# Two-layer modulated network of RWKV, local attention, HGRN and feed-forward paths

A Trainium2 kernel in Tile, and a series of changes to it. Each change is traced through the code, then its result is given.

Each of two layers runs `mix` (RWKV, two attentions and HGRN on shared projections), then `wout`, then `ffn`, on 384 tokens. Weight units are loaded by the sync queue into `ws` and split into an F32R high part `wh` and low part `wl`. TensorE forms high×high, high×low and low×high into the PSUM pools `pm`, `pr` and `pd`. `merge` interleaves generators by a build-time clock: each resumed step adds its yielded cost times its rate, so the clock fixes code order. Tile derives slots and semaphores from that order, while an `Arena` places the scratch buffers from a dry run with `Nil`.

## The inputs

The reference program's inputs, by name, type and shape:

~~~text
x_prompt: float32 [1, 128, 1024]
x_sample: float32 [1, 256, 1024]
cache_nat_kv: float32 [1, 2, 2, 128, 4, 64]
cache_swa_kv: float32 [1, 2, 2, 128, 2, 64]
state_rwkv: float32 [1, 2, 2, 4, 64, 64]
state_hgrn: float32 [1, 2, 2, 4, 64, 64]
c: float32 [1, 1024]
c_ctx: float32 [1024]
norm_g: float32 [2, 4, 1024]
mod_w: float32 [2, 1024, 6144]
mod_b: float32 [2, 6144]
w_in: float32 [2, 1024, 3712]
w_out: float32 [2, 1024, 1024]
rw_mu_rkv: float32 [2, 2, 3, 256]
rw_mu_lora: float32 [2, 2, 2, 64]
rw_w0: float32 [2, 2, 256]
rw_w2: float32 [2, 2, 64, 256]
rw_a0: float32 [2, 2, 256]
rw_a2: float32 [2, 2, 64, 256]
rw_g2: float32 [2, 128, 256]
rw_kk: float32 [2, 256]
rw_ka: float32 [2, 256]
rw_rk: float32 [2, 4, 64]
rw_lnx_w: float32 [2, 256]
rw_lnx_b: float32 [2, 256]
nat_rpb: float32 [2, 4, 15, 31]
hg_lb_logits: float32 [2, 2, 256]
hg_norm: float32 [2, 256]
swa_sink: float32 [2, 4]
ffn_w1: float32 [2, 1024, 4096]
ffn_w2: float32 [2, 4096, 1024]
~~~

## The kernel

This version passes the check below. Parts that the changes do not touch are left out, as marked.

~~~python
from contextlib import ExitStack
import numpy as np
import concourse.bacc as bacc
import concourse.bass as bass
import concourse.tile as tile
from concourse import mybir
from concourse.bass_utils import run_bass_kernel_spmd
F32 = mybir.dt.float32
F32R = mybir.dt.float32r
U8 = mybir.dt.uint8
AF = mybir.ActivationFunctionType
ALU = mybir.AluOpType
AX = mybir.AxisListType
PSUM = bass.MemoryType.PSUM
DRAM = bass.MemoryType.DRAM
L = 2
D = 1024
T = 384
DECAY = 0.6065306597126334
NEG = -1e30
LEVELS = (64, 32, 16, 8, 4, 2, 1)
MASKS = (8, 4, 2, 1, 0)
P_MU, P_ML, P_W0, P_A0, P_KK, P_KA, P_RK, P_LW, P_LB, P_HN, P_HL, P_SK = (
    0, 12, 14, 18, 22, 24, 26, 28, 30, 32, 34, 42)
NP_ = 46
C_ID, C_BO, C_MK, C_ROT, C_COS, C_SIN, C_RS, C_HS, C_SG = (
    0, 128, 256, 384, 512, 768, 1024, 1408, 1792)
NC_ = 1793
# ... lines 29 to 62 left out
def _heads(base, hs):
    return np.concatenate([np.arange(base + 64 * h, base + 64 * h + 64) for h in hs])
def _win_units():
    ar = np.arange
    units = [ar(n, n + 128) for n in range(0, 1920, 128)]
    units += [_heads(3200, (0, 2)), _heads(3200, (1, 3)), ar(3456, 3584), ar(3584, 3712), ar(1920, 2048), ar(2048, 2176)]
    units += [np.concatenate([_heads(2688, (h,)), _heads(2944, (h,))]) for h in range(4)]
    units += [ar(n, n + 128) for n in (2176, 2304, 2432, 2560)]
    return units
U_R, U_NQ, U_NV, U_SQ, U_SKV, U_HQ, U_F, U_HI, U_HG = 0, 9, 13, 15, 17, 19, 21, 25, 27
def _pack_win(w):
    out = np.empty((29, 128, 1024), np.float32)
    wk = w.reshape(8, 128, -1)
    for n, c in enumerate(_win_units()):
        out[n] = wk[:, :, c].transpose(1, 0, 2).reshape(128, 1024)
    return out
# ... lines 79 to 93 left out
def _pack_bias(rpb):
# ... lines 95 to 98 left out
    dc = np.clip((k % 64)[None, :] - (q % 64)[:, None], -15, 15) + 15
    ws = np.clip(q % 64 - 8, 0, 48)[:, None]
    ok = ((k % 64)[None, :] >= ws) & ((k % 64)[None, :] < ws + 16)
    for h in range(4):
        b = np.where(ok, rpb[h][dr, dc], np.float32(NEG))
        out[:, h, :, :256] = b.reshape(2, 128, 256).transpose(1, 0, 2)
    return out
def host_inputs(**inp):
    a = {k: np.asarray(v) for k, v in inp.items()}
    c, m, win = _constants()
    d = {
        "x": np.concatenate([a["x_prompt"][0], a["x_sample"][0]], 0),
        "cc": np.stack([a["c_ctx"].reshape(8, 128).T, a["c"][0].reshape(8, 128).T], 2).reshape(128, 16),
        "cst": c, "lvm": m.reshape(128, -1), "swm": win,
        "modw": a["mod_w"],
        "gmb": np.concatenate([a["norm_g"].reshape(L, 32, 128), a["mod_b"].reshape(L, 48, 128)], 1).transpose(2, 0, 1),
        "win": np.stack([_pack_win(a["w_in"][l]) for l in range(L)]),
        "wout": a["w_out"],
        "w1": a["ffn_w1"].reshape(L, 8, 128, 32, 128).transpose(0, 3, 2, 1, 4).reshape(L, 32, 128, 1024),
        "w2": a["ffn_w2"],
        "prm": np.stack([_pack_params(a, l) for l in range(L)]),
        "lora": np.concatenate([
            np.concatenate([a["rw_w2"], a["rw_a2"]], 2).transpose(0, 2, 1, 3).reshape(L, 128, 512),
# ... lines 122 to 128 left out
SHAPES = {
    "x": (T, D), "cc": (128, 16), "cst": (128, NC_), "lvm": (128, len(MASKS) * 128), "swm": (128, 2, 384),
    "modw": (L, D, 6 * D), "gmb": (128, L, 80),
    "win": (L, 29, 128, 1024), "wout": (L, D, D), "w1": (L, 32, 128, 1024), "w2": (L, 4 * D, D),
    "prm": (L, 128, NP_), "lora": (L, 128, 768), "nbias": (L, 128, 4, 2, 384),
    "cnat": (L, 2, 128, 256), "cswa": (L, 2, 128, 128),
    "srw": (L, 2, 4, 64, 64), "shg": (L, 2, 4, 64, 64),
}
OUTS = {
    "y": (T, D), "nat": (L, 2, 128, 256), "swa": (L, 2, 128, 128),
    "rwo": (L, 2, 4, 64, 64), "hgo": (L, 2, 4, 64, 64),
}
MIX = (5120, 12544, 15584)
P = {'wq': [8, 1, 4], 'hp': (0, 400), 'np': 3, 'we': 1, 'dp': [], 'ka': 0, 'kk': [], 'pw': '', 'lm': 'VVP', 'ld': 'VP', 'mf': 12, 'pq': [0], 'na': 2, 'nb': 2, 'pe': 'VAVA', 'xw': 4, 'fo': 28, 'wt': 4, 'xs': 2, 'mo': (60, 40), 'mr': (7.5, 7.5), 'rw': (1.4, 1.4), 'ao': (80, 100), 'ar': (1.7, 1.4), 'so': (120, 120), 'sr': (1.4, 1.7), 'ho': (0, 0), 'hr': (0.8, 0.9), 'hl': (4, 4), 'lv': (2.0, 2.0), 'ul': (1, 1), 'rw0': 1.4, 'ao0': 80, 'ar0': 1.7, 'so0': 100, 'sr0': 1.4, 'ho0': 0, 'hr0': 0.9, 'hl0': 6, 'lv0': 4.0, 'ul0': 2, 'rw1': 1.4, 'ao1': 100, 'ar1': 1.7, 'so1': 120, 'sr1': 1.7, 'ho1': 0, 'hr1': 0.9, 'hl1': 4, 'lv1': 2.0, 'ul1': 3}
def par(name, l):
    return P.get(f"{name}{l}", P[name][l])
class Nil:
    calls = 0
    part = 0
    def __getattr__(self, name):
        return self
    def __getitem__(self, i):
        return self
    def __call__(self, *a, **k):
        Nil.calls += 1
        return self
    def __enter__(self):
        return self
    def __exit__(self, *a):
        return False
class Arena:
    def __init__(self, tiles, widths, places=None):
        self.tiles, self.widths, self.places, self.items = tiles, widths, places, []
        self.cut = None
    def get(self, cols, top=False):
        cols = (cols + 31) // 32 * 32
        n = len(self.items)
        self.items.append([Nil.calls, None, cols, Nil.part, top])
        return Buf(self, n, *(self.places[n] if self.places else (0, 0)))
    def place(self):
        it = np.array([i[:4] for i in self.items])
        top = [i[4] for i in self.items]
        ends = np.cumsum(self.widths)
        starts = ends - self.widths
        life = it[:, 1] - it[:, 0]
        best, out = None, None
        for key in (-it[:, 2] * life, -it[:, 2], -life, it[:, 0], -it[:, 2] * np.sqrt(life)):
            for cap in (1000, 300, 100, 30, 0):
                cost, at = self.attempt(it, top, starts, ends, np.argsort(key, kind="stable"), cap)
                if at is not None and (best is None or cost < best):
                    best, out = cost, at
        if out is None:
            raise MemoryError(f"{sum(self.widths)} columns are too few")
        self.cost = best
        k = np.searchsorted(ends, out, side="right")
        return [(int(i), int(o - starts[i])) for i, o in zip(k, out)]
    def attempt(self, it, top, starts, ends, order, cap):
        at, done, cost = np.zeros(len(it), int), [], 0.0
        for n in order:
            a, b, c, part = it[n]
            d = np.array(done, int)
            lo, hi = at[d], at[d] + it[d, 2]
            far = np.maximum(it[d, 0] - b, a - it[d, 1])
            far = np.where((it[d, 3] != part) & (far > 0), far / P["xs"], far)
            cand = np.unique(np.concatenate([starts, ends - c, hi, lo - c]))
            k = np.minimum(np.searchsorted(ends, cand, side="right"), len(ends) - 1)
            if self.cut is not None and b > self.cut:
                cand, k = cand[k > 0], k[k > 0]
            cand = cand[(cand >= starts[k]) & (cand + c <= ends[k]) & (cand >= 0)]
            if not len(cand):
                return None, None
            if len(d):
                meet = (cand[:, None] < hi) & (cand[:, None] + c > lo)
                gap = np.where(meet, np.minimum(far, cap + 1), cap + 1).min(1)
            else:
# ... lines 204 to 207 left out
            at[n] = fit[-1] if top[n] else fit[0]
            done.append(n)
            if len(d):
                m = (at[n] < hi) & (at[n] + c > lo)
                cost += np.exp(-far[m] / 60.0).sum()
        return cost, at
class Buf:
    def __init__(self, arena, n, tile, lo):
        self.arena, self.n, self.tile, self.lo = arena, n, arena.tiles[tile], lo
    def free(self):
        self.arena.items[self.n][1] = Nil.calls
    def ap(self, *dims):
        n = int(np.prod(dims))
        t = self.tile[:, self.lo:self.lo + n]
        if len(dims) == 1:
            return t
        names = "abcde"[:len(dims)]
        kw = {n_: d for n_, d in zip(names[1:], dims[1:])}
        return t.rearrange(f"p ({' '.join(names)}) -> p {' '.join(names)}", **kw)
class Builder:
    def __init__(self, nc, tc, pools, io, dbg=None, places=None):
        self.places, self.arenas = places, []
        self.nc, self.tc, self.io, self.dbg = nc, tc, io, dbg
        self.pools = pools
        self.nunit = 0
        self.ready = []
        self.xs, self.xw, self.ntail = P['xw'], 4, 4
        self.wsets = {n: [(pools[n], n)] for n in ("ws", "wh", "wl")}
        self.turn = {n: 0 for n in self.wsets}
        self.low = (nc.vector, nc.vector, nc.gpsimd)
        self.phase, self.side = None, ExitStack()
    def pm(self):
        return self.pools["pm"].tile([128, 512], F32, name="pm", tag="pm")
    def pr(self):
        return self.pools["pr"].tile([128, 512], F32, name="pr", tag="pr")
    def pd(self):
        return self.pools["pd"].tile([128, 512], F32, name="pd", tag="pd")
    def pw(self, which):
        return self.pm() if self.win_left or str(which) not in P["pw"] else self.pd()
    def sums(self, kinds):
        self.kinds = kinds
        a = [self.bank(k) for k in kinds]
        return [a[0:2], a[2:4], a[4:6]]
    def bank(self, kind):
        return {"r": self.pr, "m": self.pm, "d": self.pd}[kind]()
    def tt(self, out, a, b, op=ALU.mult, eng=None):
        (eng or self.nc.vector).tensor_tensor(out, a, b, op=op)
    def stt(self, out, a, s, b, op0=ALU.mult, op1=ALU.mult):
        self.nc.vector.scalar_tensor_tensor(out, a, s, b, op0=op0, op1=op1)
    def ts(self, out, a, s1, s2=None, op0=ALU.mult, op1=ALU.bypass, eng=None):
        (eng or self.nc.vector).tensor_scalar(out, a, s1, s2, op0=op0, op1=op1)
    def act(self, out, a, fn, **kw):
        self.nc.scalar.activation(out, a, fn, **kw)
    def cp(self, out, a):
        self.nc.scalar.copy(out, a)
    def mm(self, out, l, r, start=True, stop=True):
        self.nc.tensor.matmul(out, l, r, start=start, stop=stop)
    def tr(self, out, a, k=128):
        self.nc.tensor.transpose(out, a, self.ident[:k, :k])
    def sigmoid_(self, e):
        self.act(e, e, AF.Ln, bias=1.0)
        self.act(e, e, AF.Exp, scale=-1.0)
    def split(self, h, l, x, l_eng=None):
        self.cp(h, x)
        self.tt(l, x, h.bitcast(F32), ALU.subtract, l_eng)
    def tap(self, name, ap, shape):
        if self.dbg is not None:
            d = self.nc.dram_tensor("dbg_" + name, shape, F32, kind="ExternalOutput").ap()
            self.nc.sync.dma_start(d, ap)
            self.dbg.append("dbg_" + name)
    def slot(self, name, dt):
        turns = self.wsets[name]
        pool, tag = turns[self.turn[name] % len(turns)]
        self.turn[name] += 1
        return pool.tile([128, 1024], dt, name=tag, tag=tag)
    def unit(self, src):
        if self.ready:
            return self.ready.pop(0)
        st = self.slot("ws", F32)
        self.nc.sync.dma_start(st, src)
        h, lo = self.slot("wh", F32R), self.slot("wl", F32R)
        self.nunit += 1
        self.split(h, lo, st, self.low[self.nunit % len(self.low)])
        return h, lo
    def prepare(self, srcs):
        assert not self.ready
        self.ready = [u for u in [self.unit(src) for src in srcs]]
    def close(self):
        if self.phase is not None:
            self.phase.close()
        self.phase = None
        self.static_slots()
    def static_slots(self):
        for n in self.wsets:
            self.wsets[n] = [(self.pools[n], n)]
    def pool(self, name, bufs, side="left"):
        return (self.phase if side == "left" else self.side).enter_context(
            self.tc.tile_pool(name=name, bufs=bufs, side=side, reuse_waits="tile"))
    def arena(self, tiles, widths):
        n = len(self.arenas)
        self.arenas.append(Arena(tiles, widths, self.places[n] if self.places else None))
        return self.arenas[-1]
    def open_mix(self):
        self.close()
        self.side.close()
        self.phase = ExitStack()
        tiles = [self.pool(f"m{i}", 1, "left" if i else "right").tile([128, w], F32, name=f"mix{i}") for i, w in enumerate(MIX)]
        self.mixing = self.arena(tiles, MIX)
        self.low = [{"V": self.nc.vector, "P": self.nc.gpsimd}[x] for x in P["lm"]]
        self.fl = lambda cols, hold=False: self.mixing.get(cols)
        self.rw = lambda cols, hold=False: self.mixing.get(cols, True)
    def open_x(self):
        if self.arenas:
            self.mixing.cut = Nil.calls
        self.side.close()
        a = self.pool("dx", 1, "right")
        self.x = [a.tile([128, D], F32, name=f"x{t}") for t in range(3)]
        self.gate = a.tile([128, 2, D], F32, name="gate")
    def open_dense(self):
        self.close()
        self.phase = ExitStack()
        self.low = [{"V": self.nc.vector, "P": self.nc.gpsimd}[x] for x in P["ld"]]
        n = MIX[1] - 4 * 4 * T
        a = self.pool("da", 1)
        self.fy = self.pool("db", 1)
        self.tmp = self.arena([a.tile([128, n], F32, name="tmp")], [n]).get
        p = self.pools
        for n, k, order in (("ws", self.xs, (0, 1)), ("wh", self.xw, (0, 1, 1)), ("wl", self.xw, (0, 1, 1))):
            q = self.pool("d" + n, k)
            self.wsets[n] = [((p[n], n), (q, "d" + n))[o] for o in order]
    def setup(self):
        nc, io, p = self.nc, self.io, self.pools
        nc.scalar.preload_act_table_set("natural_log_exp_and_others")
        c1 = p["c1"]
        cc = c1.tile([128, 8, 2], F32, name="cc")
        nc.sync.dma_start(cc, io["cc"].rearrange("p (k s) -> p k s", s=2))
        self.cst = cst = c1.tile([128, NC_], F32, name="cst")
        nc.scalar.dma_start(cst[:, 0:128], io["cst"][:, 0:128])
        self.ident = cst[:, C_ID:C_ID + 128]
        self.bo = cst[:, C_BO:C_BO + 128]
        self.eps = c1.tile([128, 3], F32, name="eps")
        nc.vector.memset(self.eps[:, 0:1], 1e-6)
        nc.vector.memset(self.eps[:, 1:2], 64e-5)
        st = c1.tile([128, 8, 32], F32, name="cstat")
        nc.gpsimd.memset(st, 0.0)
        e = c1.tile([128, 8, 2], F32, name="silu")
        self.act(e, cc, AF.Exp, scale=-1.0)
        self.sigmoid_(e)
        self.tt(st[:, :, 0:2], e, cc)
        self.cstat = st
        self.rows = [c1.tile([128, 512], F32, name=f"rows{i}") for i in range(2)]
        self.gmb = c1.tile([128, L, 80], F32, name="gmb")
# ... lines 360 to 362 left out
    def start(self):
        nc = self.nc
        self.load_x()
        acc = self.sums("rrrmmm")
        def out(q):
            for t in range(3):
                self.norm_out(t, q, acc[t][q], self.mods[0, 1], self.mods[0, 0], self.h)
        a = self.mod_sums(0, 1, 0)
        for t in range(3):
            self.norm_in(t, self.x[t], acc[t])
        b = self.mod_sums(0, 0, 0)
        self.mod_turn(0, 1, 0, a)
        a = self.mod_sums(0, 1, 1)
        self.mod_turn(0, 0, 0, b)
        self.low = [nc.vector]
        b = self.mod_sums(0, 0, 1)
        out(0)
        self.mod_turn(0, 1, 1, a)
        self.mod_turn(0, 0, 1, b)
        out(1)
        self.lvm = self.pools["c1"].tile([128, len(MASKS), 128], U8, name="lvm")
        b = self.tmp(len(MASKS) * 128)
        late = self.mods[0, 0][:, 0, 7:8]
        for dst, src in ((self.cst[:, 128:NC_], self.io["cst"][:, 128:NC_]), (b.ap(len(MASKS) * 128), self.io["lvm"])):
            nc.gpsimd.tensor_copy(dst[:, 0:1], late)
            nc.scalar.dma_start(dst, src)
        nc.gpsimd.tensor_copy(self.lvm, b.ap(len(MASKS), 128))
        b.free()
    def layer_params(self, l):
        nc, io, p = self.nc, self.io, self.pools
        self.prm = p["prm"].tile([128, NP_], F32, name="prm", tag="prm")
        nc.scalar.dma_start(self.prm, io["prm"][l])
        self.lora = p["prm"].tile([128, 768], F32, name="lora", tag="lora")
        nc.scalar.dma_start(self.lora, io["lora"][l])
        self.neg = p["prm"].tile([128, 32], F32, name="neg", tag="neg")
        self.ts(self.neg[:, 0:22], self.prm[:, P_MU:P_MU + 22], -1.0)
        self.ts(self.neg[:, 22:24], self.prm[:, P_KA:P_KA + 2], -1.0, 1.0, ALU.mult, ALU.add)
        return self.prm
    def mod_chunk(self, l, ch):
        for hf in range(2):
            yield from self.mod_half(l, ch, hf)
    def mod_half(self, l, ch, hf):
        ps = self.mod_sums(l, ch, hf)
        yield 1.9
        self.mod_turn(l, ch, hf, ps)
        yield 0.9
# ... lines 409 to 434 left out
    def mod_tile(self, l, ch):
        return self.pools["c1"].tile([128, 2, 8], F32, name=f"mod{l}{ch}")
    def mod_bias(self, l, ch):
        return self.gmb[:, l, 32 + ch * 8:40 + ch * 8].unsqueeze(1).broadcast_to([128, 2, 8])
    def mod_gain(self, l, ch, ks):
        if ch % 3:
            g = self.mods[l, ch][:, :, ks]
            gain = self.gmb[:, l, {1: 0, 2: 8, 4: 16, 5: 24}[ch]:][:, ks].unsqueeze(1).broadcast_to([128, 2, ks.stop - ks.start])
            if ch in (1, 4):
                self.stt(g, g, 1.0, gain, ALU.add, ALU.mult)
            else:
                self.tt(g, g, gain)
    def mod_done(self, l, ch):
        if ch in (2, 5):
            ps = self.pd()
            self.tr(ps[0:16, 0:128], self.mods[l, ch].rearrange("p s k -> p (s k)"))
            r = self.pools["mt"].tile([16, 128], F32, name="grow", tag="grow")
            self.cp(r, ps[0:16, 0:128])
            self.gates[l, ch] = self.pools["dram"].tile([16, 128], F32, name="gates", tag="gates")
            self.nc.gpsimd.dma_start(self.gates[l, ch], r)
    def spread_gate(self, l, ch):
        d = self.gates[l, ch].rearrange("(s k) n -> s (k n)", s=2)
        for st in range(2):
            self.nc.sync.dma_start(self.gate[:, st], d[st:st + 1].broadcast_to([128, 1024]))
    def rstd(self, out, ss, scale, eps):
        self.act(out, ss, AF.Ln, scale=scale, bias=self.eps[:, eps:eps + 1])
        self.act(out, out, AF.Exp, scale=-0.5)
    def prenorm(self, t, xt, G, M, h):
        ps = [self.bank(k) for k in self.kinds[2 * t:2 * t + 2]]
        self.norm_in(t, xt, ps)
        for q in range(2):
            self.norm_out(t, q, ps[q], G, M, h)
    def norm_in(self, t, xt, ps):
# ... lines 468 to 473 left out
        for k in range(8):
            self.tr(ps[k // 4][:, k % 4 * 128:k % 4 * 128 + 128], n[:, k * 128:k * 128 + 128])
        nb.free()
        sb.free()
    def norm_out(self, t, q, ps, G, M, h):
        st = 0 if t == 0 else 1
        hb = self.tmp(512)
        h32 = hb.ap(4, 128)
        for j in range(4):
            k = q * 4 + j
            c = slice(j * 128, j * 128 + 128)
            if P["pe"][j] == "A":
                self.act(h32[:, j], ps[:, c], AF.Identity, scale=G[:, st, k:k + 1], bias=M[:, st, k:k + 1])
            else:
                self.ts(h32[:, j], ps[:, c], G[:, st, k:k + 1], M[:, st, k:k + 1], ALU.mult, ALU.add)
        sl = (slice(None), slice(q * 4, q * 4 + 4), slice(t * 128, t * 128 + 128))
        self.split(h[0][sl], h[1][sl], h32, self.nc.gpsimd if q in P["pq"] else None)
        hb.free()
    def postnorm(self, t, xt, acc, gate):
# ... lines 493 to 495 left out
        u = ub.ap(1024)
        st = 0 if t == 0 else 1
        for hf in range(2):
            self.act(u[:, hf * 512:hf * 512 + 512], acc[hf], AF.Square, accum_out=s[:, hf:hf + 1])
        self.tt(s[:, 2:3], s[:, 0:1], s[:, 1:2], ALU.add)
        self.rstd(s[:, 3:4], s[:, 2:3], 1.0 / D, 0)
        for hf in (1, 0):
            sl = slice(hf * 512, hf * 512 + 512)
            self.stt(u[:, sl], acc[hf], s[:, 3:4], gate[:, st, sl])
            self.tt(xt[:, sl], xt[:, sl], u[:, sl], ALU.add, self.nc.gpsimd if hf else None)
        ub.free()
        sb.free()
    def h_pair(self):
        p = self.pools["h"]
        return (p.tile([128, 8, T], F32R, name="hh", tag="hh"), p.tile([128, 8, T], F32R, name="hl", tag="hl"))
    def fm(self, src, h):
        wh, wl = self.unit(src)
        ps = self.pd()
        o = ps[:, 0:T]
        for k in range(8):
            c = slice(k * 128, k * 128 + 128)
            self.mm(o, wh[:, c], h[0][:, k], k == 0, False)
            self.mm(o, wh[:, c], h[1][:, k], False, False)
            self.mm(o, wl[:, c], h[0][:, k], False, k == 7)
        return o
    def fm_first(self, srcs, h, halves=False):
        w = [self.unit(src) for src in srcs]
        ps = [self.pd(), self.pd()]
        order = ([(slice(0, T), range(4)), (slice(0, T), range(4, 8))] if halves else
                 [(slice(0, 256), range(8)), (slice(256, T), range(8))])
        for c, ks in order:
            for (wh, wl), o in zip(w, ps):
                for k in ks:
                    f = slice(k * 128, k * 128 + 128)
                    self.mm(o[:, c], wh[:, f], h[0][:, k, c], k == 0, False)
                    self.mm(o[:, c], wh[:, f], h[1][:, k, c], False, False)
                    self.mm(o[:, c], wl[:, f], h[0][:, k, c], False, k == 7)
        return [o[:, 0:T] for o in ps]
    def win(self, l, n, h):
        o = self.fm(self.io["win"][l, n], h)
        self.win_done()
        return o
    def tm(self, l, n, h, out):
        o = self.win(l, n, h)
        b = self.fl(T)
        f = b.ap(T)
        self.cp(f, o)
        ps = self.pm()[:, 0:T]
        for t in range(3):
            self.tr(ps[:, t * 128:t * 128 + 128], f[:, t * 128:t * 128 + 128])
        self.cp(out, ps.rearrange("q (t n) -> q t n", t=3))
        b.free()
    def rows_product(self, acc, yh, yl, w, first, last, tiles=(0, 1, 2)):
        wh, wl = w
        for t in tiles:
            tk = slice(t * 128, t * 128 + 128)
            for y, ws in ((yh, (wh, wl)), (yl, (wh,))):
                for wi in ws:
                    for hf in range(2):
                        self.mm(acc[t][hf], y[:, tk], wi[:, hf * 512:hf * 512 + 512],
                                first and y is yh and wi is wh, last and y is yl)
    def rwkv_in(self, l, h):
        self.raw = [self.rw(3 * T, True), self.rw(3 * T, True), self.rw(2 * T, True)]
        first = dict(zip((7, 8), self.fm_first([self.io["win"][l, U_R + n] for n in (7, 8)], h, l == 0)))
        for n in (7, 8, 0, 2, 4, 1, 3, 5):
            if n in first:
                o = first[n]
                self.win_done()
            else:
                o = self.win(l, U_R + n, h)
            dst = self.raw[n % 2].ap(3, T)[:, n // 2] if n < 6 else self.raw[2].ap(2, T)[:, n - 7]
            self.cp(dst, o)
            yield 3.9
        o = self.win(l, U_R + 6, h)
        self.gsb = self.rw(T, True)
        g = self.gsb.ap(T)
        self.act(g, o, AF.Exp, scale=-1.0)
        self.sigmoid_(g)
        yield 3.9
    def rwkv(self, l):
        nc, io, prm, neg = self.nc, self.io, self.prm, self.neg
        lora = self.lora
        wal = []
        for d in range(2):
            x = self.raw[2].ap(2, T)[:, d]
            db = self.rw(T + 1)
            dd = db.ap(T + 1)
            self.tt(dd[:, 1:T], x[:, 0:T - 1], x[:, 1:T], ALU.subtract)
            wb = self.rw(T, True)
            w = wb.ap(T)
            ml = P_ML + d
            if d == 0:
                self.ts(dd[:, 0:129:128], x[:, 0:129:128], -1.0)
                self.stt(w, dd[:, 0:T], prm[:, ml:ml + 1], x, ALU.mult, ALU.add)
            else:
                self.nc.vector.tensor_copy(dd[:, 128:385:256], x[:, 127:384:256])
                self.stt(w[:, ::-1], dd[:, 1:T + 1], neg[:, 12 + d:13 + d], x, ALU.mult, ALU.add)
            db.free()
            e = w[0:64]
            self.act(e, e, AF.Exp, scale=-2.0)
            self.sigmoid_(e)
            self.ts(e, e, 2.0, -1.0, ALU.mult, ALU.add)
            wal.append(wb)
            yield 1.5
        self.raw[2].free()
        pcb = self.rw(32, True)
        pc = pcb.ap(2, 4, 4)
        bonus, ops, self.steps = [], [[], []], {}
        for d in range(2):
            for p in range(2):
                if d == 0:
                    bonus.append(self.rw(T, True))
                ops[p].append(dict())
            yield from self.both(*(self.rwkv_unit(l, p, d, self.raw[p], wal[d], bonus[p], pc[:, p], ops[p][d])
                                   for p in range(2)), lag=par("ul", l))
            wal[d].free()
        Gb = self.rw(2 * 24 * 128, True)
        G = Gb.ap(2, 24, 128)
        for p in range(2):
            for d in range(2):
                yield from self.rwkv_products(G[:, :, (p * 2 + d) * 6:(p * 2 + d) * 6 + 6], ops[p][d])
        s0b = self.rw(512, True)
        s0 = s0b.ap(2, 256)[0:64]
        for d in range(2):
            nc.scalar.dma_start(s0[:, d].rearrange("v (h k) -> v h k", h=4), io["srw"][l, d].rearrange("h v k -> v h k"))
        yield from self.rwkv_inverse(G)
        ys = yield from self.both(*(self.rwkv_chain(l, p, G[:, :, p * 12:p * 12 + 12].rearrange("q e (d i) n -> q e d i n", d=2),
                                                    pc[:, p], *([o[n] for o in ops[p]] for n in ("RR", "SAV", "KT")), s0)
                                    for p in range(2)))
        for p in range(2):
            for o in ops[p]:
                for n in ("RR", "SAV", "KT"):
                    o[n].free()
        Gb.free()
        pcb.free()
        s0b.free()
        for p in range(2):
            yield from self.rwkv_post(p, ys[p], bonus[p])
        self.gsb.free()
    def rwkv_unit(self, l, p, d, xb, walb, bonus, pc, keep):
# ... lines 636 to 709 left out
        KK = KKb.ap(3, 256)
# ... lines 711 to 770 left out
    def rwkv_inverse(self, G4):
        nc = self.nc
        dr = self.pools["dram"].tile([2, 2, 2, 24, 32, 32], F32, name="inv", tag="inv")
        q = 96
        for par in range(2):
            A = 64 - 64 * par
# ... lines 777 to 780 left out
        X = xb.ap(32, 32)[0:q]
# ... lines 782 to 794 left out
        for par in range(2):
            A = 64 - 64 * par
# ... lines 797 to 801 left out
        for g in range(2):
            gs = slice(g * 12, g * 12 + 12)
            ub = self.rw(2 * T)
            U, V = ub.ap(2, 12, 32)[:, 0], ub.ap(2, 12, 32)[:, 1]
            R = self.pr()[:, 0:T].rearrange("q (n k) -> q n k", k=32)
            for par in range(2):
                A = 64 - 64 * par
# ... lines 809 to 815 left out
            Z = self.pr()[:, 0:T].rearrange("q (n k) -> q n k", k=32)
            for par in range(2):
                A = 64 - 64 * par
# ... lines 819 to 826 left out
    def rwkv_chain(self, l, p, G, pc, RR, SAV, KT, s0):
        nc, io = self.nc, self.io
        stb = self.rw(512)
        S = stb.ap(4, 2, 64)
# ... lines 831 to 838 left out
        Y = yb.ap(2, T)
# ... lines 840 to 844 left out
        for i in range(4):
            par = i % 2
            A = 64 - 64 * par
# ... lines 848 to 931 left out
    def rwkv_post(self, p, yb, bonus):
        prm = self.prm
        Y = yb.ap(2, T)
# ... lines 935 to 954 left out
        yield 4
    def y_block(self, n, src):
        if self.win_left:
            b = self.fl(T, True)
            self.cp(b.ap(T), src)
            self.kept.append((n, b))
        else:
            self.split(self.h[0][:, n], self.h[1][:, n], src)
    def win_done(self):
        self.win_left -= 1
        if not self.win_left:
            for n, b in self.kept:
                self.split(self.h[0][:, n], self.h[1][:, n], b.ap(T), self.nc.gpsimd)
                b.free()
            self.kept = []
    def softmax_pv(self, s, mx, n, q0):
        pass
# ... lines 972 to 1042 left out
    def rope(self, out, x):
        ps = self.pm()[:, 0:256]
        self.mm(ps, self.cst[:, C_ROT:C_ROT + 128], x)
        tb = self.fl(256)
        t = tb.ap(256)
        self.tt(t, ps, self.cst[:, C_SIN:C_SIN + 256])
        self.tt(out, x, self.cst[:, C_COS:C_COS + 256])
        self.tt(out, out, t, ALU.add)
        tb.free()
# ... lines 1052 to 1130 left out
    def hgrn_lb(self, l):
        prm = self.prm
        t = self.pools["prm"].tile([128, 24], F32, name="lb", tag="lb")
        if l == 0:
# ... lines 1135 to 1143 left out
            sm = self.pools["c1"].tile([128, 2, 4], F32, name="lbsm")
# ... lines 1145 to 1155 left out
    def hgrn_in(self, l, h):
        nc, io = self.nc, self.io
        self.hq = [self.fl(2 * T, True) for _ in range(2)]
        self.hf = [self.fl(2 * T, True) for _ in range(2)]
        self.hv = self.fl(3 * 256, True)
        self.hg = [self.fl(T, True) for _ in range(2)]
        for p in range(2):
            o = self.win(l, U_HQ + p, h)
            tb = self.fl(T)
            t = tb.ap(T)
            self.act(t, o, AF.Exp, scale=-1.0)
            self.sigmoid_(t)
            q = self.hq[p].ap(2, T)
            for j in range(2):
                js = slice(j * 64, j * 64 + 64)
                for i in range(2):
                    self.tt(q[i * 64:i * 64 + 64, j], t[js], o[js])
            tb.free()
            yield 3.9
        for hd in range(4):
            o = self.win(l, U_F + hd, h)
            self.cp(self.hf[hd // 2].ap(2, T)[:, hd % 2], o)
            yield 3.9
        v = self.hv.ap(3, 256)
        for p in range(2):
            self.tm(l, U_HI + p, h, v[:, :, p * 128:p * 128 + 128])
            yield 4.2
        for p in range(2):
            o = self.win(l, U_HG + p, h)
            g = self.hg[p].ap(T)
            self.act(g, o, AF.Exp, scale=-1.0)
            self.sigmoid_(g)
            yield 3.9
    def hgrn(self, l):
        nc, io, prm = self.nc, self.io, self.prm
        self.hgrn_lb(l)
        s0b = self.fl(256, True)
        S0 = s0b.ap(4, 64)
        for d in range(2):
            nc.scalar.dma_start(S0[d * 64:d * 64 + 64], io["shg"][l, d].rearrange("h k v -> k h v"))
        V = self.hv.ap(3, 256)
        yield from self.both(*(self.hgrn_pair(l, p, V, S0) for p in range(2)), lag=par("hl", l))
        s0b.free()
        self.hv.free()
    def hgrn_pair(self, l, p, V, S0):
# ... lines 1201 to 1302 left out
        SC = scb.ap(2, 2, 64)
# ... lines 1304 to 1345 left out
        z = zb.ap(T)
        po6 = po.rearrange("q c j v -> q (c j) v")
        for n in range(6):
            self.act(sq[:, n * 64:n * 64 + 64], po6[:, n], AF.Square, accum_out=ms[:, n:n + 1])
        self.rstd(ms, ms, 1.0 / 64, 0)
        self.tt(sb.ap(6, 64), po6, ms.unsqueeze(2).broadcast_to([128, 6, 64]))
        mb_.free()
        ps = self.pm()[:, 0:T]
        for t in range(3):
            self.tr(ps[:, t * 128:t * 128 + 128], sq[:, t * 128:t * 128 + 128])
        self.stt(z, ps, prm[:, P_HN + p:P_HN + p + 1], self.hg[p].ap(T))
        self.tap(f"yc{p}", z, (128, T))
        self.y_block(4 + p, z)
# ... lines 1359 to 1361 left out
        yield 4
    def merge(self, *gens, then=None):
        clock = [[g[0], i, g[2], g[1], g[3]] if isinstance(g, tuple) else [0.0, i, g, 1.0, 0] for i, g in enumerate(gens)]
        while clock or then:
            if then and not any(c[1] for c in clock):
                clock.append([now, len(gens), then, 1.0, 0])
                then = None
            clock.sort(key=lambda c: (c[0], c[1]))
            c = clock[0]
            now, Nil.part = c[0], c[1]
            try:
                if c[4]:
                    with self.tc.high_priority(offset=c[4]):
                        c[0] += self.step(c[2]) * c[3]
                else:
                    c[0] += self.step(c[2]) * c[3]
            except StopIteration:
                clock.remove(c)
    def step(self, gen):
        return next(gen)
    def both(self, a, b, lag=0):
        live, out, n = [a, b], {}, 0
        while live:
            for g in list(live):
                if g is b and a in live and n < lag:
                    continue
                try:
                    yield next(g)
                except StopIteration as e:
                    out[g] = e.value
                    live.remove(g)
            n += 1
        return out[a], out[b]
    def run(self, gen):
        self.merge(gen)
    def dense_end(self, units, nxt, save, ahead=()):
        w = [self.unit(src) for src, _ in units]
        if nxt is not None and not nxt[1]:
            self.static_slots()
        self.prepare(ahead)
        for t in range(3):
            for i, (src, y) in enumerate(units):
                self.rows_product(self.acc, *y, w[i], False, i == len(units) - 1, (t,))
            self.postnorm(t, self.x[t], self.acc[t], self.gate)
            if save is not None:
                (self.nc.sync if save is self.io["y"] else self.nc.scalar).dma_start(save[t * 128:t * 128 + 128], self.x[t])
            if nxt is not None:
                self.prenorm(t, self.x[t], self.mods[nxt[0], nxt[1] + 1], self.mods[nxt[0], nxt[1]], self.h)
            yield len(units) * 1.3
    def load_x(self):
        for t in range(3):
            self.nc.scalar.dma_start(self.x[t], self.home[t * 128:t * 128 + 128])
    def mix(self, l, extra=()):
        io, nc, h = self.io, self.nc, self.h
        self.open_mix()
        self.layer_params(l)
        self.win_left, self.kept = 29, []
        def attend(which):
            yield from (self.nat_in, self.swa_in)[which](l, h)
            yield from self.attention(l, which)
        def gated():
            yield from self.hgrn_in(l, h)
            yield from self.hgrn(l)
        self.run(self.rwkv_in(l, h))
        p = lambda n: par(n, l)
        self.merge((0, p("rw"), self.rwkv(l), p("hp")), (p("ao"), p("ar"), attend(0), 0), (p("so"), p("sr"), attend(1), 0), (p("ho"), p("hr"), gated(), 0), *extra, then=self.wout_early(l))
        self.open_dense()
    def wout_unit(self, l, n):
        return self.io["wout"][l, n * 128:n * 128 + 128], (self.h[0][:, n], self.h[1][:, n])
    def wout_early(self, l):
        assert not self.win_left and not self.kept
        self.open_x()
        self.load_x()
        self.spread_gate(l, 2)
        self.acc = self.sums("ddmmmr")
        for n in (2, 3, 6, 7, 4, 5):
            s, y = self.wout_unit(l, n)
            self.rows_product(self.acc, *y, self.unit(s), n == 2, False)
            yield 3.9 * P["we"]
    def wout(self, l):
        yield from self.dense_end([self.wout_unit(l, n) for n in (0, 1)], (l, 3), None, [self.io["w1"][l, n] for n in range(P["na"])])
    def ffn(self, l, layers):
        nc, io, h = self.nc, self.io, self.h
        fs = [self.fy.tile([128, 4, T], F32R, name=f"f{i}") for i in range(4)]
        self.acc = self.sums("rrrmmm")
        last = l == layers - 1
        tail = []
        for j in range(33):
            if j < 32:
                if j == 0:
                    first = self.fm_first([io["w1"][l, i] for i in range(2)], h)
                o = first[j] if j < 2 else self.fm(io["w1"][l, j], h)
                rb = self.tmp(T)
                r = rb.ap(T)
                self.act(r, o, AF.Relu)
                self.tt(r, r, r)
                fh, fl = (fs[j // 4 % 2 * 2 + i][:, j % 4] for i in range(2))
                self.split(fh, fl, r, nc.gpsimd if j % 2 else nc.vector)
                rb.free()
                yield 3.9
            if j:
                n = j - 1
                u = (io["w2"][l, n * 128:n * 128 + 128], [fs[n // 4 % 2 * 2 + i][:, n % 4] for i in range(2)])
                if n < 32 - self.ntail:
                    self.rows_product(self.acc, *u[1], self.unit(u[0]), n == 0, False)
                    yield 3.9
                else:
                    tail.append(u)
        self.spread_gate(l, 5)
        save = io["y"] if last else self.pools["dram"].tile([T, D], F32, name="xsave", tag="xsave")
        yield from self.dense_end(tail, None if last else (l + 1, 0), save, [] if last else [io["win"][l + 1, U_R + n] for n in (7, 8)[:P["nb"]]])
        self.home = save
    def build(self, layers=L):
        nc, io = self.nc, self.io
        self.open_x()
        self.open_dense()
        self.home = io["x"]
        self.setup()
        p = self.pools["h"]
        self.h = (p.tile([128, 8, T], F32R, name="hh"), p.tile([128, 8, T], F32R, name="hl"))
        def mod(l, chunks):
            for ch in chunks:
                yield from self.mod_chunk(l, ch)
        def later(chunks):
            for ch in chunks:
                yield from self.mod_chunk(*ch)
        self.start()
        for l in range(layers):
            self.mix(l, [(par("mo", l), par("mr", l), mod(l, (2, 4, 3, 5)), 0)])
            self.run(self.wout(l))
            self.merge(self.ffn(l, layers), *([(P["fo"], P["mf"], later([(l + 1, n) for n in (1, 0)]), 0)]  if l < layers - 1 else []))
        self.close()
        self.side.close()
def places(layers):
    nil = Nil()
    b = Builder(nil, nil, {n: nil for n in ("c1", "ws", "wh", "wl", "h", "prm", "mt", "pm", "pr", "pd", "dram")},
                {n: nil for n in (*SHAPES, *OUTS)})
    b.build(layers)
    return [a.place() for a in b.arenas]
def program(layers=L, dbg=None):
    nc = bacc.Bacc("TRN2", target_bir_lowering=False, num_devices=1)
    io = {}
    for n, s in SHAPES.items():
        io[n] = nc.dram_tensor(n, s, F32, kind="ExternalInput").ap()
    for n, s in OUTS.items():
        io[n] = nc.dram_tensor(n, s, F32, kind="ExternalOutput").ap()
    with tile.TileContext(nc, schedule_with_timeline_sim=True) as tc:
        with ExitStack() as es:
            pool = lambda n, b, **kw: es.enter_context(tc.tile_pool(name=n, bufs=b, **kw))
            pools = {
                "c1": pool("c1", 1), "ws": pool("ws", 3), "wh": pool("wh", 2), "wl": pool("wl", 2),
                "h": pool("h", 1), "prm": pool("prm", 1), "mt": pool("mt", 1),
                "pm": pool("pm", 6 - P["np"], space=PSUM), "pr": pool("pr", P["np"], space=PSUM), "pd": pool("pd", 2, space=PSUM),
                "dram": pool("dram", 2, space=DRAM),
            }
            Builder(nc, tc, pools, io, dbg, places(layers)).build(layers)
    return nc
def kernel(**inp):
    ins = host_inputs(**inp)
    nc = program()
    r = run_bass_kernel_spmd(nc, [ins], core_ids=[0])
    o = r.results[0]
    y = np.asarray(o["y"])
    return (y[None, 0:128], y[None, 128:384],
            np.asarray(o["nat"]).reshape(1, L, 2, 128, 4, 64), np.asarray(o["swa"]).reshape(1, L, 2, 128, 2, 64),
            np.asarray(o["rwo"])[None], np.asarray(o["hgo"])[None])
~~~

## The check

Each version is built for the chip and then run in the instruction-level simulator with its race detector on. The run must end, and the outputs must be finite and agree with the reference within bounds. A version can fail by a data race (a PSUM bank conflict among them), a semaphore race, a deadlock, NaN or inf, wrong values, a read of memory that it has not written, or a refusal by the build. The simulator fills memory that was never written with NaN and refuses most reads of bytes that still belong to an earlier tile. Tile gives a tile its slot at its first write; tiles of one tag take their slots in the order in which the code first writes them, while other ready work may be reordered; a deadlock over slots is found when the kernel is built.

## Change 1, to the kernel above

~~~diff
--- before.py
+++ after.py
@@ -139,7 +139,7 @@
     "rwo": (L, 2, 4, 64, 64), "hgo": (L, 2, 4, 64, 64),
 }
 MIX = (5120, 12544, 15584)
-P = {'wq': [8, 1, 4], 'hp': (0, 400), 'np': 3, 'we': 1, 'dp': [], 'ka': 0, 'kk': [], 'pw': '', 'lm': 'VVP', 'ld': 'VP', 'mf': 12, 'pq': [0], 'na': 2, 'nb': 2, 'pe': 'VAVA', 'xw': 4, 'fo': 28, 'wt': 4, 'xs': 2, 'mo': (60, 40), 'mr': (7.5, 7.5), 'rw': (1.4, 1.4), 'ao': (80, 100), 'ar': (1.7, 1.4), 'so': (120, 120), 'sr': (1.4, 1.7), 'ho': (0, 0), 'hr': (0.8, 0.9), 'hl': (4, 4), 'lv': (2.0, 2.0), 'ul': (1, 1), 'rw0': 1.4, 'ao0': 80, 'ar0': 1.7, 'so0': 100, 'sr0': 1.4, 'ho0': 0, 'hr0': 0.9, 'hl0': 6, 'lv0': 4.0, 'ul0': 2, 'rw1': 1.4, 'ao1': 100, 'ar1': 1.7, 'so1': 120, 'sr1': 1.7, 'ho1': 0, 'hr1': 0.9, 'hl1': 4, 'lv1': 2.0, 'ul1': 3}
+P = {'wq': [8, 1, 4], 'hp': (0, 400), 'np': 3, 'we': 1, 'dp': [], 'ka': 0, 'kk': [], 'pw': '', 'lm': 'VVP', 'ld': 'VP', 'mf': 6.5, 'pq': [0], 'na': 2, 'nb': 2, 'pe': 'VAVA', 'xw': 4, 'fo': 28, 'wt': 4, 'xs': 2, 'mo': 60, 'mr': 7.5, 'rw': (1.4, 1.4), 'ao': (80, 100), 'ar': (1.7, 1.4), 'so': (120, 120), 'sr': (1.4, 1.7), 'ho': (0, 0), 'hr': (0.8, 0.9), 'hl': (4, 4), 'lv': (2.0, 2.0), 'ul': (1, 1), 'rw0': 1.4, 'ao0': 80, 'ar0': 1.7, 'so0': 100, 'sr0': 1.4, 'ho0': 0, 'hr0': 0.9, 'hl0': 6, 'lv0': 4.0, 'ul0': 2, 'rw1': 1.4, 'ao1': 100, 'ar1': 1.7, 'so1': 120, 'sr1': 1.7, 'ho1': 0, 'hr1': 0.9, 'hl1': 4, 'lv1': 2.0, 'ul1': 3}
 def par(name, l):
     return P.get(f"{name}{l}", P[name][l])
 class Nil:
@@ -1487,9 +1487,10 @@
                 yield from self.mod_chunk(*ch)
         self.start()
         for l in range(layers):
-            self.mix(l, [(par("mo", l), par("mr", l), mod(l, (2, 4, 3, 5)), 0)])
+            self.mix(l, [(P["mo"], P["mr"], mod(l, (2, 4, 3)), 0)] if l == 0 else [])
             self.run(self.wout(l))
-            self.merge(self.ffn(l, layers), *([(P["fo"], P["mf"], later([(l + 1, n) for n in (1, 0)]), 0)]  if l < layers - 1 else []))
+            chunks = [(l, 5)] if l == layers - 1 else [(l, 5)] + [(l + 1, n) for n in (1, 0, 2, 4, 3)]
+            self.merge(self.ffn(l, layers), (P["fo"], P["mf"], later(chunks), 0))
         self.close()
         self.side.close()
 def places(layers):
~~~

The modulation chunk 5 of each layer, and chunks 2, 4 and 3 of the second layer, move from the merge in mix to the merge with ffn, at a new rate. Two things are to be checked: whether every mods and gates entry is complete, and still intact, when prenorm or spread_gate reads it, and whether mod_half takes no unit that prepare put into self.ready.

`mod_half` yields 1.9 and 0.9, so a two-half chunk costs 5.6, or 36.4 at rate 6.5. In layer 0's ffn merge the six chunks start at 28, 64.4, 100.8, 137.2, 173.6 and 210. `dense_end` follows sixty yields of 3.9, at 234. Chunk (0, 5) ends at 64.4, and (1, 1) and (1, 0) by 137.2, before `spread_gate` and `prenorm`. Chunks (1, 2), (1, 4) and (1, 3) are read in layer 1, after `merge` drains every generator. In the first `mix`, `then` waits for chunks 2, 4 and 3. Layer 1's chunk 5 also ends at 64.4.

Each `mod{l}{ch}` is its own tile. Of the `gates` tiles, (0, 2) is read in `wout_early` before (1, 2) is written, and (0, 5) at 234 before (1, 5). Every entry is complete and intact.

`fm_first` empties `self.ready` at clock 0, and the next `prepare` is at 234. The last `mod_sums` begins at 228.2; the `mod_turn` at 240.55 is handed the finished `ps`. No sums are formed while prepared units wait.

Verdict: it passes the check.

Result: the version passed the check.

## Change 2, to the kernel above

This one passes the check and is taken as given; a later change starts from it.

~~~diff
--- before.py
+++ after.py
@@ -230,6 +230,7 @@
         self.nc, self.tc, self.io, self.dbg = nc, tc, io, dbg
         self.pools = pools
         self.nunit = 0
+        self.kept_w = {}
         self.ready = []
         self.xs, self.xw, self.ntail = P['xw'], 4, 4
         self.wsets = {n: [(pools[n], n)] for n in ("ws", "wh", "wl")}
@@ -283,6 +284,13 @@
     def unit(self, src):
         if self.ready:
             return self.ready.pop(0)
+        return self.fetch(src)
+    def fetch(self, src):
+        if isinstance(src, tuple):
+            h, lo = self.slot("wh", F32R), self.slot("wl", F32R)
+            self.nc.sync.dma_start(h.bitcast(F32), src[0])
+            self.nc.sync.dma_start(lo.bitcast(F32), src[1])
+            return h, lo
         st = self.slot("ws", F32)
         self.nc.sync.dma_start(st, src)
         h, lo = self.slot("wh", F32R), self.slot("wl", F32R)
~~~

## Change 3, on top of change 2

~~~diff
--- before.py
+++ after.py
@@ -139,7 +139,7 @@
     "rwo": (L, 2, 4, 64, 64), "hgo": (L, 2, 4, 64, 64),
 }
 MIX = (5120, 12544, 15584)
-P = {'wq': [8, 1, 4], 'hp': (0, 400), 'np': 3, 'we': 1, 'dp': [], 'ka': 0, 'kk': [], 'pw': '', 'lm': 'VVP', 'ld': 'VP', 'mf': 12, 'pq': [0], 'na': 2, 'nb': 2, 'pe': 'VAVA', 'xw': 4, 'fo': 28, 'wt': 4, 'xs': 2, 'mo': (60, 40), 'mr': (7.5, 7.5), 'rw': (1.4, 1.4), 'ao': (80, 100), 'ar': (1.7, 1.4), 'so': (120, 120), 'sr': (1.4, 1.7), 'ho': (0, 0), 'hr': (0.8, 0.9), 'hl': (4, 4), 'lv': (2.0, 2.0), 'ul': (1, 1), 'rw0': 1.4, 'ao0': 80, 'ar0': 1.7, 'so0': 100, 'sr0': 1.4, 'ho0': 0, 'hr0': 0.9, 'hl0': 6, 'lv0': 4.0, 'ul0': 2, 'rw1': 1.4, 'ao1': 100, 'ar1': 1.7, 'so1': 120, 'sr1': 1.7, 'ho1': 0, 'hr1': 0.9, 'hl1': 4, 'lv1': 2.0, 'ul1': 3}
+P = {'wq': [8, 1, 4], 'hp': (0, 400), 'np': 3, 'we': 1, 'dp': [], 'ka': 0, 'kk': [], 'pw': '', 'lm': 'VVP', 'ld': 'VP', 'mf': 12, 'pq': [0], 'na': 2, 'nb': 2, 'pe': 'VAVA', 'xw': 4, 'fo': 28, 'wt': 4, 'xs': 2, 'mo': (60, 40), 'mr': (7.5, 7.5), 'ps': 5.8, 'po': 6, 'rw': (1.4, 1.4), 'ao': (80, 100), 'ar': (1.7, 1.4), 'so': (120, 120), 'sr': (1.4, 1.7), 'ho': (0, 0), 'hr': (0.8, 0.9), 'hl': (4, 4), 'lv': (2.0, 2.0), 'ul': (1, 1), 'rw0': 1.4, 'ao0': 80, 'ar0': 1.7, 'so0': 100, 'sr0': 1.4, 'ho0': 0, 'hr0': 0.9, 'hl0': 6, 'lv0': 4.0, 'ul0': 2, 'rw1': 1.4, 'ao1': 100, 'ar1': 1.7, 'so1': 120, 'sr1': 1.7, 'ho1': 0, 'hr1': 0.9, 'hl1': 4, 'lv1': 2.0, 'ul1': 3}
 def par(name, l):
     return P.get(f"{name}{l}", P[name][l])
 class Nil:
@@ -297,6 +297,21 @@
         self.nunit += 1
         self.split(h, lo, st, self.low[self.nunit % len(self.low)])
         return h, lo
+    def presplit(self, l):
+        for name, n in [("win", U_R + 7), ("win", U_R + 8)] + [("win", n) for n in (0, 2, 4, 1, 3, 5, 6, *range(9, 29))] + [("wout", n) for n in (2, 3, 6, 7, 4, 5, 0, 1)]:
+            w = self.io[name][l, n] if name == "win" else self.io[name][l, n * 128:n * 128 + 128]
+            h, lo = self.fetch(w)
+            out = []
+            for i, t in enumerate((h, lo)):
+                d = self.pools["spl"].tile([128, 1024], F32, name=f"s{name}{n}{i}", tag=f"s{name}{n}{i}")
+                self.nc.sync.dma_start(d, t.bitcast(F32))
+                out.append(d)
+            self.kept_w[name, l, n] = tuple(out)
+            yield P["ps"]
+    def weight(self, name, l, n):
+        if (name, l, n) in self.kept_w:
+            return self.kept_w[name, l, n]
+        return self.io[name][l, n] if name in ("win", "w1") else self.io[name][l, n * 128:n * 128 + 128]
     def prepare(self, srcs):
         assert not self.ready
         self.ready = [u for u in [self.unit(src) for src in srcs]]
@@ -305,9 +320,11 @@
             self.phase.close()
         self.phase = None
         self.static_slots()
-    def static_slots(self):
+    def static_slots(self, spare=False):
         for n in self.wsets:
-            self.wsets[n] = [(self.pools[n], n)]
+            self.wsets[n] = [(self.pools[n], n)] * 2
+            if spare and n != "ws":
+                self.wsets[n].append((self.pools["ws"], "ws"))
     def pool(self, name, bufs, side="left"):
         return (self.phase if side == "left" else self.side).enter_context(
             self.tc.tile_pool(name=name, bufs=bufs, side=side, reuse_waits="tile"))
@@ -540,7 +557,7 @@
                     self.mm(o[:, c], wl[:, f], h[0][:, k, c], False, k == 7)
         return [o[:, 0:T] for o in ps]
     def win(self, l, n, h):
-        o = self.fm(self.io["win"][l, n], h)
+        o = self.fm(self.weight("win", l, n), h)
         self.win_done()
         return o
     def tm(self, l, n, h, out):
@@ -1405,7 +1422,7 @@
     def dense_end(self, units, nxt, save, ahead=()):
         w = [self.unit(src) for src, _ in units]
         if nxt is not None and not nxt[1]:
-            self.static_slots()
+            self.static_slots(True)
         self.prepare(ahead)
         for t in range(3):
             for i, (src, y) in enumerate(units):
@@ -1430,12 +1447,13 @@
         def gated():
             yield from self.hgrn_in(l, h)
             yield from self.hgrn(l)
+        self.static_slots(l > 0)
         self.run(self.rwkv_in(l, h))
         p = lambda n: par(n, l)
         self.merge((0, p("rw"), self.rwkv(l), p("hp")), (p("ao"), p("ar"), attend(0), 0), (p("so"), p("sr"), attend(1), 0), (p("ho"), p("hr"), gated(), 0), *extra, then=self.wout_early(l))
         self.open_dense()
     def wout_unit(self, l, n):
-        return self.io["wout"][l, n * 128:n * 128 + 128], (self.h[0][:, n], self.h[1][:, n])
+        return self.weight("wout", l, n), (self.h[0][:, n], self.h[1][:, n])
     def wout_early(self, l):
         assert not self.win_left and not self.kept
         self.open_x()
@@ -1477,7 +1495,7 @@
                     tail.append(u)
         self.spread_gate(l, 5)
         save = io["y"] if last else self.pools["dram"].tile([T, D], F32, name="xsave", tag="xsave")
-        yield from self.dense_end(tail, None if last else (l + 1, 0), save, [] if last else [io["win"][l + 1, U_R + n] for n in (7, 8)[:P["nb"]]])
+        yield from self.dense_end(tail, None if last else (l + 1, 0), save, [] if last else [self.weight("win", l + 1, U_R + n) for n in (7, 8)[:P["nb"]]])
         self.home = save
     def build(self, layers=L):
         nc, io = self.nc, self.io
@@ -1497,12 +1515,12 @@
         for l in range(layers):
             self.mix(l, [(par("mo", l), par("mr", l), mod(l, (2, 4, 3, 5)), 0)])
             self.run(self.wout(l))
-            self.merge(self.ffn(l, layers), *([(P["fo"], P["mf"], later([(l + 1, n) for n in (1, 0)]), 0)]  if l < layers - 1 else []))
+            self.merge(self.ffn(l, layers), *([(P["fo"], P["mf"], later([(l + 1, n) for n in (1, 0)]), 0), (P["po"], 1.0, self.presplit(l + 1), 0)] if l < layers - 1 else []))
         self.close()
         self.side.close()
 def places(layers):
     nil = Nil()
-    b = Builder(nil, nil, {n: nil for n in ("c1", "ws", "wh", "wl", "h", "prm", "mt", "pm", "pr", "pd", "dram")},
+    b = Builder(nil, nil, {n: nil for n in ("c1", "ws", "wh", "wl", "h", "prm", "mt", "pm", "pr", "pd", "dram", "spl")},
                 {n: nil for n in (*SHAPES, *OUTS)})
     b.build(layers)
     return [a.place() for a in b.arenas]
@@ -1520,7 +1538,7 @@
                 "c1": pool("c1", 1), "ws": pool("ws", 3), "wh": pool("wh", 2), "wl": pool("wl", 2),
                 "h": pool("h", 1), "prm": pool("prm", 1), "mt": pool("mt", 1),
                 "pm": pool("pm", 6 - P["np"], space=PSUM), "pr": pool("pr", P["np"], space=PSUM), "pd": pool("pd", 2, space=PSUM),
-                "dram": pool("dram", 2, space=DRAM),
+                "dram": pool("dram", 2, space=DRAM), "spl": pool("spl", 1, space=DRAM),
             }
             Builder(nc, tc, pools, io, dbg, places(layers)).build(layers)
     return nc
~~~

During the first layer's ffn, presplit stores both halves of the next layer's win and wout weights in DRAM, later loads fetch them by DMA, and static_slots can lend ws slots to wh and wl. Two things are to be checked: whether F32R tiles filled through bitcast(F32) are valid matmul operands, and whether the wsets rotation lets every tile get a slot while prepare's units are held.

`fetch` takes `wh` and `wl` tiles as F32R even when the slot comes from pool `ws`, since `slot` passes `dt` on. The `spl` tiles are F32, and store and load both use `bitcast(F32)`, so neither DMA casts; the Trainium skill's DMA page confines casts to GpSimd. The bytes are those `split` wrote, and all 74 halves have their own tag. Matmuls therefore see F32R on both sides with unchanged bits.

`presplit` makes 37 trips from clock 6 at 5.8, the last at 214.8, while `dense_end` begins at 60 × 3.9 = 234. Its tiles are read only by `split` and the stores, so they hold nothing for a matmul. At 234 `static_slots(True)` gives `wh`, `wh`, `ws` and `wl`, `wl`, `ws`. Each `fetch` advances both turns together, so of two prepared units at most one lies in `ws`, taking two of its three slots. Otherwise they take two of two in `wh` and `wl`, freed by tail matmuls that read no prepared unit. `fm_first` pops both before layer 1's merge, and later `fm` calls and `wout_early` consume each unit in the same step, so every request is met.

Verdict: it passes the check.

Result: the version passed the check.

## Change 4, on top of change 3

~~~diff
--- before.py
+++ after.py
@@ -139,7 +139,7 @@
     "rwo": (L, 2, 4, 64, 64), "hgo": (L, 2, 4, 64, 64),
 }
 MIX = (5120, 12544, 15584)
-P = {'wq': [8, 1, 4], 'hp': (0, 400), 'np': 3, 'we': 1, 'dp': [], 'ka': 0, 'kk': [], 'pw': '', 'lm': 'VVP', 'ld': 'VP', 'mf': 12, 'pq': [0], 'na': 2, 'nb': 2, 'pe': 'VAVA', 'xw': 4, 'fo': 28, 'wt': 4, 'xs': 2, 'mo': (60, 40), 'mr': (7.5, 7.5), 'ps': 5.8, 'po': 6, 'rw': (1.4, 1.4), 'ao': (80, 100), 'ar': (1.7, 1.4), 'so': (120, 120), 'sr': (1.4, 1.7), 'ho': (0, 0), 'hr': (0.8, 0.9), 'hl': (4, 4), 'lv': (2.0, 2.0), 'ul': (1, 1), 'rw0': 1.4, 'ao0': 80, 'ar0': 1.7, 'so0': 100, 'sr0': 1.4, 'ho0': 0, 'hr0': 0.9, 'hl0': 6, 'lv0': 4.0, 'ul0': 2, 'rw1': 1.4, 'ao1': 100, 'ar1': 1.7, 'so1': 120, 'sr1': 1.7, 'ho1': 0, 'hr1': 0.9, 'hl1': 4, 'lv1': 2.0, 'ul1': 3}
+P = {'wq': [8, 1, 4], 'hp': (0, 400), 'np': 3, 'we': 1, 'dp': [], 'ka': 0, 'kk': [], 'pw': '', 'lm': 'VVP', 'ld': 'VP', 'mf': 12, 'pq': [0], 'na': 2, 'nb': 2, 'pe': 'VAVA', 'xw': 4, 'fo': 28, 'wt': 4, 'xs': 2, 'mo': (60, 40), 'mr': (7.5, 7.5), 'ps': 6.4, 'po': 6, 'rw': (1.4, 1.4), 'ao': (80, 100), 'ar': (1.7, 1.4), 'so': (120, 120), 'sr': (1.4, 1.7), 'ho': (0, 0), 'hr': (0.8, 0.9), 'hl': (4, 4), 'lv': (2.0, 2.0), 'ul': (1, 1), 'rw0': 1.4, 'ao0': 80, 'ar0': 1.7, 'so0': 100, 'sr0': 1.4, 'ho0': 0, 'hr0': 0.9, 'hl0': 6, 'lv0': 4.0, 'ul0': 2, 'rw1': 1.4, 'ao1': 100, 'ar1': 1.7, 'so1': 120, 'sr1': 1.7, 'ho1': 0, 'hr1': 0.9, 'hl1': 4, 'lv1': 2.0, 'ul1': 3}
 def par(name, l):
     return P.get(f"{name}{l}", P[name][l])
 class Nil:
@@ -300,7 +300,7 @@
     def presplit(self, l):
         for name, n in [("win", U_R + 7), ("win", U_R + 8)] + [("win", n) for n in (0, 2, 4, 1, 3, 5, 6, *range(9, 29))] + [("wout", n) for n in (2, 3, 6, 7, 4, 5, 0, 1)]:
             w = self.io[name][l, n] if name == "win" else self.io[name][l, n * 128:n * 128 + 128]
-            h, lo = self.fetch(w)
+            h, lo = self.unit(w)
             out = []
             for i, t in enumerate((h, lo)):
                 d = self.pools["spl"].tile([128, 1024], F32, name=f"s{name}{n}{i}", tag=f"s{name}{n}{i}")
@@ -581,7 +581,7 @@
                                 first and y is yh and wi is wh, last and y is yl)
     def rwkv_in(self, l, h):
         self.raw = [self.rw(3 * T, True), self.rw(3 * T, True), self.rw(2 * T, True)]
-        first = dict(zip((7, 8), self.fm_first([self.io["win"][l, U_R + n] for n in (7, 8)], h, l == 0)))
+        first = dict(zip((7, 8), self.fm_first([self.weight("win", l, U_R + n) for n in (7, 8)], h, l == 0)))
         for n in (7, 8, 0, 2, 4, 1, 3, 5):
             if n in first:
                 o = first[n]
~~~

In presplit, self.fetch(w) becomes self.unit(w) and the pace ps goes from 5.8 to 6.4, while rwkv_in takes its first two sources from self.weight. Two things are to be checked: whether self.ready is empty at each of presplit's unit calls, given when dense_end runs prepare, and whether self.weight gives fm_first sources for units 7 and 8 that match the pairs unit returns.

`presplit` starts at clock 6 and has 37 entries, each now costing 6.4, so trip 36 runs at 6 + 35 × 6.4 = 230 and trip 37 at 236.4. `ffn` yields 3.9 sixty times, 32 for w1 and 28 for w2, and enters `dense_end` at 234. There `self.prepare(ahead)` leaves the pairs of win units 7 and 8 in `self.ready`. The last entry, `("wout", 1)`, comes after it: `unit(w)` ignores `w`, pops the pair of unit 7, and its halves are stored as `kept_w["wout", 1, 1]`.

`self.weight` returns the right tuples for 7 and 8, stored by the first two trips. But `fm_first` calls `unit` for 7 while one pair remains, so it gets the pair of unit 8; the call for 8 finds `self.ready` empty and fetches 8 again.

In layer 1 `self.raw[2]` thus holds unit 8's product twice, which feeds `rwkv` and its final state, and `wout` multiplies block 1 by unit 7's weights. All shapes are [128, 1024], so nothing is refused; the layer 1 RWKV state and both `y` outputs are wrong.

Verdict: it gives wrong values.

Result: the version gave wrong values.

~~~text
output 0 (1, 128, 1024): relative error 1.972e-01 (under 2e-2 is asked for); farthest at (0, 126, 302): 0.589857816696167 for 2.6093692779541016
output 1 (1, 256, 1024): relative error 7.690e-02 (under 2e-2 is asked for); farthest at (0, 194, 252): 1.3258862495422363 for 2.3090906143188477
output 2 (1, 2, 2, 128, 4, 64): relative error 2.326e-06 (under 2e-2 is asked for); farthest at (0, 1, 0, 88, 3, 27): 1.6851564645767212 for 1.6851766109466553
output 3 (1, 2, 2, 128, 2, 64): relative error 2.320e-06 (under 2e-2 is asked for); farthest at (0, 1, 0, 27, 0, 36): 0.011441404931247234 for 0.011460691690444946
output 4 (1, 2, 2, 4, 64, 64): relative error 1.684e-01 (under 2e-2 is asked for); farthest at (0, 1, 0, 2, 59, 44): 1.9508811235427856 for 4.221975326538086
[cut]
~~~
